# A change to a kernel

A Trainium2 kernel in Tile. Each change is traced through the code before it is run; then its result is given, and at the end why.

## The inputs

From the reference program:

~~~python
D_MODEL = 2048
BATCH = 1
SEQ = 256
DEPTH = 1
POOL_WIDTH = D_MODEL // 4
POOL_WINDOWS = (2, 4, 8, 16)
N_POOL_GROUPS = len(POOL_WINDOWS)
POOL_GROUP = POOL_WIDTH // N_POOL_GROUPS
RWKV_WIDTH = D_MODEL - POOL_WIDTH
HEAD_SIZE = 64
N_RWKV_HEADS = RWKV_WIDTH // HEAD_SIZE
DECAY_LORA = 64
AAA_LORA = 64
GATE_LORA = 224
RWKV_IN = 3 * RWKV_WIDTH + DECAY_LORA + AAA_LORA + GATE_LORA
IN_WIDTH = POOL_WIDTH + RWKV_IN
D_FF = 5632
MACARON_WEIGHT = 0.5
N_SUBLAYERS = 3
N_MOD = 3
NORM_EPS = 1e-6
LN_X_EPS = 1e-5 * HEAD_SIZE
kernel_name = 'hybrid_pool_rwkv7_macaron_block'
_drawn_inputs = setup_inputs
def setup_inputs(seed: int = 0) -> dict:
    key = jax.random.key(seed)
    ks = jax.random.split(key, 32)
    f32 = jnp.float32
    L, D = DEPTH, D_MODEL
    def nrm(k, shape, scale):
        return jax.random.normal(k, shape, f32) * scale
    return {
        'x': nrm(ks[0], (BATCH, SEQ, D), 1.0),
        'c': nrm(ks[1], (BATCH, D), 1.0),
        'w_ada': nrm(ks[2], (L, D, N_SUBLAYERS * N_MOD * D), 0.1 * D ** -0.5),
        'b_ada': nrm(ks[3], (L, N_SUBLAYERS * N_MOD * D), 0.02),
        'norm_pre': 1.0 + nrm(ks[4], (L, N_SUBLAYERS, D), 0.05),
        'norm_post': 1.0 + nrm(ks[5], (L, N_SUBLAYERS, D), 0.05),
        'ffn1_w_gate': nrm(ks[6], (L, D, D_FF), D ** -0.5),
        'ffn1_w_up': nrm(ks[7], (L, D, D_FF), D ** -0.5),
        'ffn1_w_down': nrm(ks[8], (L, D_FF, D), D_FF ** -0.5),
        'w_in': nrm(ks[9], (L, D, IN_WIDTH), D ** -0.5),
        'mu_shift': jax.random.uniform(ks[10], (L, RWKV_IN), f32, 0.0, 1.0),
        'pool_w': nrm(ks[11], (L, N_POOL_GROUPS, POOL_GROUP, POOL_GROUP), POOL_GROUP ** -0.5),
        'pool_scale': 1.0 + nrm(ks[12], (L, POOL_WIDTH), 0.1),
        'w0': jax.random.uniform(ks[13], (L, RWKV_WIDTH), f32, -6.0, 1.0),
        'w2': nrm(ks[14], (L, DECAY_LORA, RWKV_WIDTH), 0.1 * DECAY_LORA ** -0.5),
        'a0': nrm(ks[15], (L, RWKV_WIDTH), 0.1),
        'a2': nrm(ks[16], (L, AAA_LORA, RWKV_WIDTH), 0.5 * AAA_LORA ** -0.5),
        'g2': nrm(ks[17], (L, GATE_LORA, RWKV_WIDTH), GATE_LORA ** -0.5),
        'k_k': 0.85 + nrm(ks[18], (L, RWKV_WIDTH), 0.05),
        'k_a': 1.0 + nrm(ks[19], (L, RWKV_WIDTH), 0.05),
        'r_k': nrm(ks[20], (L, N_RWKV_HEADS, HEAD_SIZE), 0.1),
        'lnx_w': 1.0 + nrm(ks[21], (L, RWKV_WIDTH), 0.05),
        'lnx_b': nrm(ks[22], (L, RWKV_WIDTH), 0.02),
        'w_out': nrm(ks[23], (L, D, D), D ** -0.5),
        'ffn2_w_gate': nrm(ks[24], (L, D, D_FF), D ** -0.5),
        'ffn2_w_up': nrm(ks[25], (L, D, D_FF), D ** -0.5),
        'ffn2_w_down': nrm(ks[26], (L, D_FF, D), D_FF ** -0.5),
    }
def setup_inputs(seed=0):
    import zlib
    import numpy as np
    out = dict(_drawn_inputs(seed))
    spreads = {}
    factors = {'w2': 8.0, 'k_k': 2.977, 'lnx_b': 5.743}
    for name, (base, spread) in spreads.items():
        noise = np.random.default_rng([zlib.crc32(name.encode()), seed]).standard_normal(out[name].shape)
        drawn = base * np.exp(spread * noise) if base else spread * noise
        out[name] = jnp.asarray(drawn.astype(out[name].dtype))
    for name, factor in factors.items():
        out[name] = (out[name] * factor).astype(out[name].dtype)
    return out
~~~

## The kernel

This version passes the check below. Parts that the changes do not touch are left out, as marked.

~~~python
# ... lines 1 to 4 stand in the diff
import concourse.tile as tile
from concourse import mybir
from concourse.bass_utils import run_bass_kernel_spmd
F32 = mybir.dt.float32
F32R = mybir.dt.float32r
AF = mybir.ActivationFunctionType
ALU = mybir.AluOpType
PSUM = bass.MemoryType.PSUM
P = 128
T = 256
D = 2048
KD = D // P
DFF = 5632
EPS = 1e-6
LN_EPS = 1e-5 * 64
FF_GROUPS = (12, 12, 12, 8)
FF_OUTER = 6
# ... lines 22 to 28 left out
NC = T // C
B = 8
LEVEL0 = B.bit_length() - 1
LOG_DECAY = -float(np.exp(-0.5))
CONST_LAYOUT = (("ident", P), ("blocks", P), ("center", C), ("tri", P), ("gmask", P),
                ("lmask", 6 * C), ("eye", C), ("recip", 4 * 16),
                ("same", P), ("bmask", C // B), ("imask", B))
def constant_pack():
    p, f = np.arange(P)[:, None], np.arange(P)[None, :]
    q, j = p % C, np.arange(C)[None, :]
    same = (p // C == f // C).astype(np.float32)
    levels = []
    for i in range(6):
        s = 1 << i
        levels.append((q == j) | ((q // (2 * s) == j // (2 * s)) & (q % (2 * s) >= s) & (j % (2 * s) < s)))
    recip = np.concatenate([1.0 / np.minimum(np.arange(1, 17), w) for w in POOL_WINDOWS])
    parts = {
        "ident": p == f,
# ... lines 47 to 51 left out
        "eye": q == j,
        "recip": np.broadcast_to(recip, (P, 64)),
        "same": p // B == f // B,
        "bmask": q // B == np.arange(C // B)[None, :],
        "imask": q % B == np.arange(B)[None, :],
    }
    return np.ascontiguousarray(np.concatenate([parts[k].astype(np.float32) for k, _ in CONST_LAYOUT], 1))
class Block:
    def __init__(self, ctx, tc, I, out):
        self.ctx, self.tc, self.nc, self.I, self.out = ctx, tc, tc.nc, I, out
        pool = lambda name, bufs, **kw: ctx.enter_context(tc.tile_pool(name=name, bufs=bufs, **kw))
# ... lines 63 to 68 stand in the diff
        return f"{s}_{self.uid}"
    def tile(self, pool, shape, dt=F32, tag=None, **kw):
        return pool.tile(shape, dt, tag=tag, name=self.name(tag), **kw)
    def constants(self):
        nc, const = self.nc, self.const
        width = sum(w for _, w in CONST_LAYOUT)
        ct = self.tile(const, [P, width], tag="consts")
        nc.sync.dma_start(ct, self.I["consts"])
        at = 0
        for key, w in CONST_LAYOUT:
            setattr(self, key, ct[:, at:at + w])
            at += w
        self.ones = self.tile(const, [P, P], tag="ones")
        nc.vector.memset(self.ones, 1.0)
        self.eps = self.tile(const, [P, 1], tag="eps")
        nc.vector.memset(self.eps, EPS)
        self.ln_eps = self.tile(const, [P, 1], tag="ln_eps")
        nc.vector.memset(self.ln_eps, LN_EPS)
    def load_columns(self, groups):
# ... lines 88 to 90 left out
        for key, ap in groups:
            n = ap.shape[0] // P
            off = 0
            while off < n:
                take = min(n - off, P - used)
                cur.append((key, ap, off, take, used))
                used += take
                off += take
                if used == P:
                    sets.append((cur, used))
                    cur, used = [], 0
        if cur:
            sets.append((cur, used))
        with self.tc.tile_pool(name="psc", bufs=2, space=PSUM) as psc, \
                self.tc.tile_pool(name="stage", bufs=2) as stage:
            for si, (items, used) in enumerate(sets):
                st = self.tile(stage, [P, P], tag="stage")
                for key, ap, off, take, at in items:
                    nc.sync.dma_start(st[at:at + take, :],
                                      ap[off * P:(off + take) * P].rearrange("(n p) -> n p", p=P))
                ps = self.tile(psc, [P, P], tag="psc")
                nc.tensor.transpose(ps[:, :used], st[:used, :], self.ident[:used, :used])
                ct = self.tile(self.const, [P, P], tag=f"cols{si}")
                nc.vector.tensor_copy(ct[:, :used], ps[:, :used])
                for key, ap, off, take, at in items:
                    self.col.setdefault(key, []).append((off, take, ct, at))
                if any(it[0] == "a0" for it in items):
                    ng = self.tile(self.const, [P, P], tag=f"ng{si}")
                    nc.vector.tensor_scalar(ng[:, :used], ct[:, :used], -1.0, None, ALU.mult)
                    for key, ap, off, take, at in items:
                        self.col.setdefault("-" + key, []).append((off, take, ng, at))
# ... lines 122 to 127 left out
        for off, take, ct, at in self.col[key]:
# ... lines 129 to 132 left out
        for off, take, ct, at in self.col[key]:
# ... lines 134 to 136 left out
    def load(self, w, kt0, nkt, c0, nc_, tag="raw", bufs=None):
        raw = self.tile(self.raws, [P, nkt, nc_], tag=tag, **({"bufs": bufs} if bufs else {}))
        self.nc.sync.dma_start(
            raw, w[kt0 * P:(kt0 + nkt) * P, c0:c0 + nc_].rearrange("(k p) c -> p k c", p=P))
        return raw
    def split(self, raw):
        nc = self.nc
        shape = list(raw.shape)
        hi = self.tile(self.split_pool, shape, F32R, tag="hi")
        lo = self.tile(self.split_pool, shape, F32R, tag="lo")
        with self.tc.high_priority():
            nc.scalar.copy(hi, raw)
            nc.vector.tensor_tensor(lo, raw, hi.bitcast(F32), ALU.subtract)
        return hi, lo
    def mm3(self, ps, hi, lo, x, start, stop):
        nc = self.nc
        nc.tensor.matmul(ps, hi, x[:, 0, :], start=start, stop=False)
        nc.tensor.matmul(ps, hi, x[:, 1, :], start=False, stop=False)
        nc.tensor.matmul(ps, lo, x[:, 0, :], start=False, stop=stop)
    def ada_begin(self, order):
# ... lines 157 to 159 left out
        self.mod = self.tile(self.const, [P, 9, KD], tag="mod")
    def ada_step(self, psum):
# ... lines 162 to 166 left out
        if k4 == 0:
            self.acc = [self.tile(self.accs, [P, 512], tag="acc") for _ in cols]
        for half in range(2):
            raws = [self.load(self.I["w_ada"], 4 * k4 + 2 * half, 2, v * D + q * 512, 512, "ada", self.ada_bufs)
                    for v, q in cols]
            for i in range(2):
                k = 4 * k4 + 2 * half + i
                ck = self.csilu[:, k:k + 1]
                for raw, acc in zip(raws, self.acc):
                    if k == 0:
                        nc.vector.tensor_scalar(acc, raw[:, i, :], ck, None, ALU.mult)
                    else:
                        nc.vector.scalar_tensor_tensor(acc, raw[:, i, :], ck, acc, ALU.mult, ALU.add)
        if k4 == 3:
            for (v, q), acc in zip(cols, self.acc):
                ps = self.tile(psum, [P, 512], tag="mm")
                for j in range(4):
                    nc.tensor.transpose(ps[:, j * P:(j + 1) * P], acc[:, j * P:(j + 1) * P], self.ident)
                m = self.mod[:, v, 4 * q:4 * q + 4]
                nc.vector.tensor_reduce(m, ps.rearrange("p (j t) -> p j t", j=4), mybir.AxisListType.X, ALU.add)
                for a, n_, ap in self.columns("b_ada", v * KD + 4 * q, 4):
                    nc.vector.tensor_tensor(m[:, a:a + n_], m[:, a:a + n_], ap, ALU.add)
# ... lines 189 to 199 left out
    def ln_exp(self, *args, **kw):
        a = self.nc.scalar.activation(*args, **kw)
        self.tc.add_manual_dep(
            a.ins, self.table.ins.name,
            mybir.DependencyInfo(mybir.DependencyClass.NoSync, mybir.DependencyReason.DATA),
            reason="activation table")
        return a
    def rsqrt(self, out, x, v, tmp, scale, bias):
        nc = self.nc
        if x is not None:
            nc.vector.tensor_scalar(v, x, scale, bias, ALU.mult, ALU.add)
        self.ln_exp(out, v, AF.Ln)
        self.ln_exp(out, out, AF.Exp, scale=-0.5)
# ... lines 213 to 218 stand in the diff
        nc.vector.tensor_tensor(block[:, 0, :], block[:, 0, :], block[:, 1, :], ALU.add)
        nc.tensor.matmul(ps, self.ones, block[:, 0, :], start=first, stop=last)
# ... lines 221 to 227 stand in the diff
        for q in range(4):
            sq = self.work()
            self.nc.scalar.activation(sq, self.xT[:, 4 * q:4 * q + 4, :], AF.Square)
            self.sums(ps, sq, q == 0, q == 3)
# ... lines 232 to 238 stand in the diff
            nc.vector.scalar_tensor_tensor(gs[:, a:a + n], self.mod[:, 3 * s + 1, 4 * q + a:4 * q + a + n], 1.0, ap,
                                           ALU.add, ALU.mult)
# ... lines 241 to 253 stand in the diff
        for a, n, ap in self.columns("norm_post", s * KD, KD):
            nc.vector.scalar_tensor_tensor(g[:, a:a + n], self.mod[:, 3 * s + 2, a:a + n], 1.0, ap,
                                           ALU.add, ALU.mult)
# ... lines 257 to 287 stand in the diff
            nc.vector.tensor_tensor(t, r, szz, ALU.mult)
            nc.vector.scalar_tensor_tensor(t, sxz, 2.0, t, ALU.mult, ALU.add)
# ... lines 290 to 300 stand in the diff
            block(q)
            for i, (w, c0, n, outs, parts) in enumerate(loads):
                raw = self.load(w, 4 * q, 4, c0, n)
                tick(q, i)
                nk = min(4, piece // n)
                if parts is not None:
                    banks = [outs() for _ in range(n // (2 * P))]
                    row = [(i * P, banks[i // 2][:, i % 2, :], i % 2 == 0, i % 2 == 1) for i in range(n // P)]
                else:
                    row = outs
                for pc in range(0, 4, nk):
                    hi, lo = self.split(raw[:, pc:pc + nk, :])
                    for off, ps, first, last in row:
                        for k in range(nk):
                            kt = 4 * q + pc + k
                            cs = slice(off, off + P)
                            start, stop = (pc + k == 0, pc + k == 3) if parts is not None else (kt == 0, kt == KD - 1)
                            self.mm3(ps, hi[:, k, cs], lo[:, k, cs], self.hT[:, kt], first and start, last and stop)
                if parts is not None:
                    for i, ps in enumerate(banks):
                        part = parts[:, 2 * i:2 * i + 2, :]
                        if q == 0:
                            nc.scalar.copy(part, ps)
                        else:
                            nc.vector.tensor_tensor(part, part, ps, ALU.add)
    def ffn(self, wg, wu, wd, every, mm, actp, block, outer_tick, spill, post_begin):
        nc = self.nc
        chunk = 0
        def tick(more=True):
            nonlocal chunk
            chunk += 1
            if more and chunk % every == 0:
                self.ada_step(mm)
        def act(gate, up):
            nonlocal last
            s = self.tile(actp, [P, T], tag="silu", bufs=2)
            last = nc.scalar.activation(s, gate, AF.Silu)
            nc.vector.tensor_tensor(s, s, up, ALU.mult)
            a = self.tile(actp, [P, 2, T], F32R, tag="act")
            nc.scalar.copy(a[:, 0, :], s)
            nc.vector.tensor_tensor(a[:, 1, :], s, a[:, 0, :].bitcast(F32), ALU.subtract)
            acts.append(a)
        last = None
        acts = []
        pss = [[self.tile(mm, [P, 2, T], tag="mm") for _ in range(FF_OUTER // 2)] for _ in range(2)]
        pick = lambda which, f: pss[which][f // 2][:, f % 2, :]
        loads = []
        for f in range(0, FF_OUTER, 4):
            for which, w in enumerate((wg, wu)):
                n = min(4, FF_OUTER - f)
                loads.append((w, f * P, n * P, [(i * P, pick(which, f + i), i % 2 == 0, i % 2 == 1)
                                                for i in range(n)], None))
        for f in range(0, spill, 2):
            for which, w in enumerate((wg, wu)):
                part = 2 * f + 2 * which
                loads.append((w, (FF_OUTER + f) * P, 2 * P, lambda: self.tile(mm, [P, 2, T], tag="mm"),
                              self.yT[:, part:part + 2, :]))
        self.outer(loads, block, outer_tick, 1024)
        for f in range(FF_OUTER):
            act(pick(0, f), pick(1, f))
        for f in range(spill):
            at = 2 * (f - f % 2) + f % 2
            act(self.yT[:, at, :], self.yT[:, at + 2, :])
        f0 = 0
        for gi, n in enumerate(FF_GROUPS):
            for f in range(f0 if gi else FF_OUTER + spill, f0 + n, 2):
                pss = []
                for w in (wg, wu):
                    ps = [self.tile(mm, [P, 2, T], tag="mm")[:, 0, :] for _ in range(2)]
                    pss.append(ps)
                    for kc in range(2):
                        raw = self.load(w, 8 * kc, 8, f * P, 2 * P)
                        tick()
                        for pc in range(2):
                            hi, lo = self.split(raw[:, 4 * pc:4 * pc + 4, :])
                            for c in range(2):
                                for k in range(4):
                                    kt = 8 * kc + 4 * pc + k
                                    cs = slice(c * P, (c + 1) * P)
                                    self.mm3(ps[c], hi[:, k, cs], lo[:, k, cs], self.hT[:, kt],
# ... lines 381 to 410 stand in the diff
        nc = self.nc
        with self.tc.tile_pool(name="psx", bufs=4, space=PSUM) as psx:
            for tt in range(2):
                raw = self.load(self.I["x"], tt, 1, 0, D)[:, 0, :]
                for q in range(4):
                    ps = self.tile(psx, [P, 512], tag="psx")
                    for j in range(4):
                        nc.tensor.transpose(ps[:, j * P:(j + 1) * P], raw[:, (4 * q + j) * P:(4 * q + j + 1) * P],
# ... lines 419 to 457 stand in the diff
            self.ada_step(self.mm)
    def mixer(self, ctx):
        nc, tc, I = self.nc, self.tc, self.I
        pool = lambda name, bufs, **kw: ctx.enter_context(tc.tile_pool(name=name, bufs=bufs, **kw))
        self.chunks = 0
        self.mm = pool("mmx", 2, space=PSUM)
        self.pa = pool("pa", 1, space=PSUM)
# ... lines 465 to 470 stand in the diff
        xa = self.tile(self.w1, [P, T], tag="xa")
        xg = self.tile(self.w1, [P, 2, T], tag="xg")
        nc.vector.memset(xw[C:C + 1, :], 1.0)
        last = []
        def lora(i, ps):
            if i == 0:
                self.shift(xa, ps, "mu_shift", 36)
                last.append(nc.scalar.activation(xw[:C, :], xa[:C, :], AF.Tanh))
            else:
                key, j = (("mu_shift", 37), ("mu_tail", 0))[i - 1]
                t = self.tile(self.small, [P, T], tag="t1", bufs=4)
                self.shift(t, ps, key, j)
                last.append(nc.scalar.activation(xg[:, i - 1, :], t, AF.Sigmoid))
        state, rkv = {}, {}
        def take(which, j, ps):
            t = self.tile(self.w2p, [P, T], tag="rkv"[which], bufs=4)
            self.shift(t, ps, "mu_shift", which * NP + j)
            rkv[j, which] = t
        def stage(n):
            if n - 2 in state:
                self.rwkv_b(n - 2, state[n - 2])
            if n - 1 in state:
                self.rwkv_m(n - 1, state[n - 1])
        bank = lambda tag: self.tile(self.pa, [P, 2, T], tag=tag)
        banks = [bank(t) for t in ("sa", "ga", "pb", "zb", "sb")]
        loads = [(w_in, lora0, 352, [(0, banks[0][:, 0, :], True, False), (P, banks[0][:, 1, :], False, True),
                                     (352 - P, banks[1][:, 0, :], True, True)], None)]
# ... lines 498 to 504 stand in the diff
        self.xw, self.xa, self.xg = xw, xa, xg
        for i in range(2):
            for which in range(3):
                take(which, i, banks[2 + which][:, i, :])
        for g in range(NP // 2):
            lw = self.load_lora(g)
            if g:
                for which in range(3):
                    self.dense(w_in, POOL_WIDTH + which * R + g * 2 * P, 2, self.hT,
                               lambda i, ps: take(which, 2 * g + i, ps))
            for i in range(2):
                j = 2 * g + i
                stage(j)
                state[j] = self.rwkv_a(j, *(rkv[j, w] for w in range(3)), lw, i)
        stage(NP)
        stage(NP + 1)
        for h in range(2):
            self.dense(w_in, h * 2 * P, 2, self.hT, lambda i, ps: self.pool_branch(2 * h + i, ps))
        for k in range(KD):
            y = self.yT[:, k, :]
            nc.scalar.copy(self.hT[:, k, 0, :], y)
# ... lines 526 to 536 stand in the diff
        PAD = 16
        pw = self.tile(self.w2p, [P, P], tag="pool_w", bufs=1)
        nc.sync.dma_start(pw, self.I["pool_w"][i])
        work = self.tile(self.w2p, [P, 2, NC, P], tag="G", bufs=3).rearrange("p a c t -> p (a c t)")
        u, *s = [work[:, n * (PAD + T):(n + 1) * (PAD + T)] for n in range(3)]
        for t in [u] + s:
            nc.vector.memset(t[:, :PAD], 0.0)
        nc.scalar.copy(u[:, PAD:], ps)
        cur, step = u, 1
        while step < win:
            nxt = s[0] if cur is not s[0] else s[1]
            nc.vector.tensor_tensor(nxt[:, PAD:], cur[:, PAD:], cur[:, PAD - step:PAD + T - step], ALU.add)
            cur, step = nxt, 2 * step
        pooled = s[0] if cur is not s[0] else s[1]
        head, rest = slice(PAD, PAD + 16), slice(PAD + 16, PAD + T)
        nc.vector.scalar_tensor_tensor(pooled[:, rest], cur[:, rest], 1.0 / win, u[:, rest], ALU.mult, ALU.subtract)
        nc.vector.tensor_tensor(pooled[:, head], cur[:, head], self.recip[:, i * 16:(i + 1) * 16], ALU.mult)
# ... lines 554 to 556 left out
        nc.scalar.activation(self.yT[:, i, :], po, AF.Copy, scale=self.column("pool_scale", i))
    def load_lora(self, g):
        nc, I = self.nc, self.I
        cs = slice(g * 2 * P, (g + 1) * 2 * P)
        w2 = self.tile(self.w2p, [C + 1, 2 * P], tag="lw2")
        a2 = self.tile(self.w2p, [P, 2 * P], tag="la2")
        g2 = self.tile(self.w2p, [P, 2, 2 * P], tag="lg2")
        nc.sync.dma_start(w2[:C, :], I["w2"][:, cs])
        nc.sync.dma_start(w2[C:C + 1, :], I["w0"][cs].rearrange("(n p) -> n p", n=1))
        nc.sync.dma_start(a2[C:, :], I["a2"][:, cs])
        nc.sync.dma_start(g2[:, 0, :], I["g2"][:P, cs])
        nc.vector.memset(g2[:32, 1, :], 0.0)
        nc.sync.dma_start(g2[32:, 1, :], I["g2"][P:, cs])
        return w2, a2, g2
    def rwkv_a(self, j, r, k, v, lw, i):
        nc = self.nc
        w2, a2, g2 = lw
        cs = slice(i * P, (i + 1) * P)
        hs = (slice(0, C), slice(C, P))
        t1 = lambda: self.tile(self.small, [P, T], tag="t1", bufs=4)
# ... lines 577 to 579 left out
        ps = sa()
        for tt in range(2):
            nc.tensor.matmul(ps[:, tt * P:(tt + 1) * P], self.xw[:, tt * P:(tt + 1) * P], w2[:, cs],
                             start=True, stop=True)
        nc.tensor.matmul(ps[:, T:], a2[C:, cs], self.xa[C:, :], start=True, stop=True)
        e = self.tile(self.w2p, [P, 2 * T], tag="sig", bufs=1)
        self.ln_exp(e[:, :T], ps[:, :T], AF.Exp, scale=-1.0)
        self.ln_exp(e[:, T:], ps[:, T:], AF.Exp, scale=-1.0, bias=self.column("-a0", j))
        self.ln_exp(e, e, AF.Ln, bias=1.0)
        self.ln_exp(e, e, AF.Exp, scale=-1.0)
# ... lines 590 to 592 left out
        nc.scalar.activation(sq, k, AF.Square, scale=k_k)
        ps = sa()
        L, ns = ps[:, :T], ps[:, T:]
        for tt in range(2):
# ... lines 597 to 602 left out
        self.ln_exp(Wi, L, AF.Exp, scale=-1.0)
# ... lines 604 to 609 left out
        nc.scalar.activation(kp, a, AF.Identity, bias=self.column("1-k_a", j), scale=self.column("k_a", j))
# ... lines 611 to 620 left out
        G = self.tile(self.w2p, [P, 2, NC, P], tag="G", bufs=3)
# ... lines 622 to 634 left out
        ps = sa()[:, :T]
        nc.tensor.matmul(ps, self.blocks, rk, start=True, stop=True)
# ... lines 637 to 639 left out
    def rwkv_m(self, j, st):
# ... lines 641 to 645 left out
        zb = lambda: self.tile(self.pa, [P, 512], tag="zb")
# ... lines 647 to 657 left out
        ps = pb()[:, :NC * B * B]
        nc.tensor.matmul(ps, self.same, dg.rearrange("p c s t -> p (c s t)"), start=True, stop=True)
        ps = ps.rearrange("p (c s t) -> p c s t", c=NC, s=B)
        x = self.tile(self.w1, [P, NC, B], tag="x")
        nc.vector.tensor_copy(x, self.imask.unsqueeze(1).broadcast_to([P, NC, B]))
        for s_ in range(B - 1):
            n = B - 1 - s_
            tmp = self.tile(self.w1, [P, NC, B], tag="xt")
# ... lines 666 to 670 left out
        ps = ch(pb()[:, :T])
# ... lines 672 to 695 left out
        ps = pb()[:, :NC * H].rearrange("p (c t) -> p c t", c=NC)
# ... lines 697 to 701 left out
        ps = zb()[:, :NC * H].rearrange("p (c t) -> p c t", c=NC)
# ... lines 703 to 708 left out
        ps = ch(pb()[:, :T])
# ... lines 710 to 720 left out
        ps = zb().rearrange("p (c t) -> p c t", c=NC)
# ... lines 722 to 725 left out
    def rwkv_b(self, j, st):
# ... lines 727 to 729 left out
        sb = lambda n: self.tile(self.pa, [P, 512], tag="sb")[:, :n]
        t2 = lambda: self.tile(self.w2p, [P, T], tag="t2", bufs=3)
        yp = self.tile(self.pa, [P, 512], tag="y")[:, :T]
        for c in range(NC):
            ps = sb(C)
            for h in range(2):
                q = hs[1 - h] if c == 0 else slice(0, P)
                nc.tensor.matmul(ps[hs[h]], G[q, h, c, :C], S0[q, c, h, :], start=True, stop=True)
            rh = self.tile(self.w2p, [P, C], tag="rh")
            nc.scalar.copy(rh, ps)
            ps = sb(C)
            for h in range(2):
                nc.tensor.matmul(ps[hs[h]], X[hs[h], c], rh[hs[h]], start=True, stop=True)
            nc.scalar.copy(SV[hs[0], c, 0, :], ps[hs[0]])
            nc.vector.tensor_copy(SV[hs[1], c, 1, :], ps[hs[1]])
            if c < NC - 1:
                ps = sb(C)
                for h in range(2):
                    nc.tensor.matmul(ps[hs[h]], bt[:, c, hs[h]], SV[:, c, h, :], start=True, stop=True)
                for h in range(2):
                    if c == 0:
                        nc.scalar.copy(S0[hs[h], 1, h, :], ps[hs[h]])
                    else:
                        nc.vector.scalar_tensor_tensor(S0[hs[h], c + 1, h, :], S0[hs[h], c, h, :],
                                                       W[hs[h], c, :], ps[hs[h]], ALU.mult, ALU.add)
            ts = slice(c * C, (c + 1) * C)
# ... lines 756 to 760 left out
        nc.scalar.activation(sq, yp, AF.Square)
        ps = sb(T)
        nc.tensor.matmul(ps, self.blocks, sq, start=True, stop=True)
        var, inv = t2(), t2()
        self.rsqrt(inv, ps, var, sq, 1.0 / C, LN_EPS)
        nc.vector.scalar_tensor_tensor(inv, yp, self.column("lnx_w", j), inv, ALU.mult, ALU.mult)
        nc.vector.scalar_tensor_tensor(inv, inv, self.column("lnx_b", j), st["bv"], ALU.add, ALU.add)
        ps = sb(T)
        for kt in range(2):
            nc.tensor.matmul(ps, st["g2"][:, kt, st["cs"]], self.xg[:, kt, :], start=kt == 0, stop=kt == 1)
        nc.vector.tensor_tensor(self.yT[:, 4 + j, :], inv, ps, ALU.mult)
    def vectors(self):
        I = self.I
        return [("norm_pre", I["norm_pre"]), ("norm_post", I["norm_post"]), ("c", I["c"]),
                ("pool_scale", I["pool_scale"]), ("k_k", I["k_k"]),
                ("b_ada", I["b_ada"]), ("a0", I["a0"]), ("k_a", I["k_a"]), ("r_k", I["r_k"]),
                ("lnx_w", I["lnx_w"]), ("lnx_b", I["lnx_b"]), ("mu_shift", I["mu_shift"][:38 * P]),
                ("mu_tail", I["mu_shift"][RWKV_IN - P:])]
    def begin(self):
        nc = self.nc
        self.xT = self.tile(self.big, [P, KD, T], tag="xT")
        self.yT = self.tile(self.big, [P, KD, T], tag="yT")
        self.hT = self.tile(self.big, [P, KD, 2, T], F32R, tag="hT")
        self.load_columns(self.vectors())
        self.csilu = self.tile(self.const, [P, KD], tag="csilu")
        for a, n, ap in self.columns("c", 0, KD):
            self.use_ln_exp([nc.scalar.activation(self.csilu[:, a:a + n], ap, AF.Silu)])
        self.load_x()
    def phase(self, ctx, raws, split, ada_bufs):
        tc = self.tc
# ... lines 791 to 807 stand in the diff
                    self.ada_step(mm)
                self.pre_block(0, q)
            def outer_tick(q, i):
                if i % 2 == 0 and q < 3:
                    self.ada_step(mm)
            self.ffn(I["ffn1_w_gate"], I["ffn1_w_up"], I["ffn1_w_down"], 3, mm, actp, block, outer_tick, FF_SPILL,
                     lambda banks: (self.ada_finish(5, mm), self.post_begin(0, 0.5, banks)))
            self.post_end(True)
        with ExitStack() as ph:
            self.phase(ph, 2, 4, 2)
# ... lines 818 to 831 stand in the diff
FLAT = {"c", "b_ada", "norm_pre", "norm_post", "mu_shift", "pool_scale", "w0", "a0", "k_k", "k_a", "r_k",
        "lnx_w", "lnx_b"}
def host_layout(inputs):
    arrays = {}
    for n in NAMES:
        a = np.asarray(inputs[n])[0]
        arrays[n] = np.ascontiguousarray(a.reshape(-1) if n in FLAT else a)
    arrays["consts"] = constant_pack()
    return arrays
def kernel(**inputs):
    arrays = host_layout(inputs)
    nc = bacc.Bacc("TRN2", target_bir_lowering=False, num_devices=1)
    I = {n: nc.dram_tensor(f"in_{n}_dram", a.shape, F32, kind="ExternalInput").ap() for n, a in arrays.items()}
    out = nc.dram_tensor("out_0_dram", (T, D), F32, kind="ExternalOutput").ap()
    with tile.TileContext(nc) as tc, ExitStack() as ctx:
        Block(ctx, tc, I, out).run()
    r = run_bass_kernel_spmd(nc, [{f"in_{n}_dram": a for n, a in arrays.items()}], core_ids=[0])
    return np.asarray(r.results[0]["out_0_dram"]).reshape(1, T, D)
~~~

## The check

Each version is built for the chip and then run in the instruction-level simulator with its race detector on. The run must end, and the outputs must be finite and agree with the reference within bounds. A version can fail by a data race, a semaphore race, a deadlock, NaN or inf, wrong values, a read of memory that it has not written, or a refusal by the build. The simulator fills memory that was never written with NaN and refuses most reads of bytes that still belong to an earlier tile. Tile gives a tile its slot at its first write; tiles of one tag take their slots in the order in which the code first writes them, while other ready work may be reordered; a deadlock over slots is found when the kernel is built. The race detector takes semaphore waits and drains, with what follows from them, as order. Queue order serves between TensorE's matmuls and transposes, except in the row-tile case below; on another engine it does not order a compute instruction's write after an earlier compute instruction's read, whatever the distance. It also counts as data races, when nothing orders them, two engines on one PSUM bank and 32-partition quadrant, reads included; two matmuls from different row tiles of one tiling mode into one bank and quadrant; and two Pool instructions in which different Q7 cores both read or both write the same 16 partitions, the cores being counted from each operand's start partition. A wait on an engine's compute instruction covers its earlier compute instructions. Most reads of SBUF or PSUM bytes last written under another tensor's name are refused, padding included.

## Change 1, to the kernel above

~~~diff
--- before.py
+++ after.py
@@ -1,4 +1,5 @@
 from contextlib import ExitStack
+from itertools import cycle
 import numpy as np
 import concourse.bacc as bacc
 import concourse.bass as bass
@@ -63,6 +64,7 @@
         self.const = pool("const", 1)
         self.big = pool("big", 1)
         self.accs = pool("accs", 2)
+        self.small = pool("small", 2)
         self.uid = 0
     def name(self, s):
         self.uid += 1
@@ -213,6 +215,14 @@
         nc.scalar.activation(tmp, out, AF.Square)
         nc.vector.scalar_tensor_tensor(tmp, v, -0.5, tmp, ALU.mult, ALU.mult)
         nc.vector.scalar_tensor_tensor(out, tmp, 1.5, out, ALU.add, ALU.mult)
+    def rsqrt_now(self, out, x, v, tmp, scale, bias):
+        nc = self.nc
+        self.ln_exp(out, x, AF.Ln, scale=scale, bias=bias)
+        nc.vector.tensor_scalar(v, x, -0.5 * scale, -0.5 * EPS, ALU.mult, ALU.add)
+        self.ln_exp(out, out, AF.Exp, scale=-0.5)
+        nc.vector.tensor_tensor(tmp, v, out, ALU.mult)
+        nc.vector.tensor_tensor(tmp, tmp, out, ALU.mult)
+        nc.vector.scalar_tensor_tensor(out, tmp, 1.5, out, ALU.add, ALU.mult)
     def sums(self, ps, block, first, last):
         nc = self.nc
         nc.vector.tensor_tensor(block[:, :2, :], block[:, :2, :], block[:, 2:, :], ALU.add)
@@ -221,7 +231,7 @@
     def rstd(self, ss, key):
         r = self.tile(self.const, [P, T], tag=key)
         v, tmp = (self.tile(self.small, [P, T], tag="t1", bufs=4) for _ in range(2))
-        self.rsqrt(r, ss, v, tmp, 1.0 / D, EPS)
+        self.rsqrt_now(r, ss, v, tmp, 1.0 / D, self.eps)
         return r
     def pre_begin(self, psum):
         ps = self.tile(psum, [P, 512], tag="mm")[:, :T]
@@ -232,7 +242,7 @@
         self.sxx = self.tile(self.const, [P, T], tag="sxx")
         self.nc.scalar.copy(self.sxx, ps)
         self.pre_r = self.rstd(self.sxx, "rpre")
-    def pre_block(self, s, q):
+    def pre_block(self, s, q, n=4):
         nc = self.nc
         gs = self.tile(self.small, [P, 4], tag="gs")
         for a, n, ap in self.columns("norm_pre", s * KD + 4 * q, 4):
@@ -241,13 +251,19 @@
         t = self.work()
         for i in range(4):
             nc.scalar.activation(t[:, i, :], self.xT[:, 4 * q + i, :], AF.Copy, scale=gs[:, i:i + 1])
-        nc.vector.tensor_tensor(t, t, self.pre_r.unsqueeze(1).broadcast_to([P, 4, T]), ALU.mult)
         for i in range(4):
+            if i % n == 0:
+                nc.vector.tensor_tensor(t[:, i:i + n, :], t[:, i:i + n, :],
+                                        self.pre_r.unsqueeze(1).broadcast_to([P, n, T]), ALU.mult)
             k = 4 * q + i
             sh = self.mod[:, 3 * s, k:k + 1]
             nc.scalar.activation(self.hT[:, k, 0, :], t[:, i, :], AF.Identity, bias=sh)
             nc.vector.scalar_tensor_tensor(self.hT[:, k, 1, :], t[:, i, :], sh, self.hT[:, k, 0, :].bitcast(F32),
                                            ALU.add, ALU.subtract)
+    def next_block(self, s, q):
+        n = 4 if q else 1
+        self.post_update(q, n)
+        self.pre_block(s, q, n)
     def post_begin(self, s, weight, banks):
         nc = self.nc
         g = self.tile(self.small, [P, KD], tag="gpost")
@@ -257,31 +273,51 @@
         if weight != 1.0:
             nc.vector.tensor_scalar(g, g, weight, None, ALU.mult)
         self.post_g, self.post_s = g, banks
+    def post_sums(self, tiles, first=False, last=False):
+        for ps, t in zip(self.post_s, tiles):
+            self.nc.tensor.matmul(ps, self.ones, t, start=first, stop=last)
     def post_block(self, q):
         nc = self.nc
-        n = 1 if q == 3 else 4
-        for k in range(4 * q, 4 * q + 4, n):
-            y, x = self.yT[:, k:k + n, :], self.xT[:, k:k + n, :]
-            first, last = k == 0, k == KD - n
-            for i in range(3):
-                if i == 1:
-                    for j in range(n):
-                        nc.scalar.activation(y[:, j, :], y[:, j, :], AF.Copy, scale=self.post_g[:, k + j:k + j + 1])
-                    if len(self.post_s) == 1:
-                        break
-                w = self.work()[:, :n, :]
-                if i == 1:
-                    nc.vector.tensor_tensor(w, x, y, ALU.mult)
-                else:
-                    nc.scalar.activation(w, y, AF.Square)
-                ps = self.post_s[i]
-                if n == 4:
-                    self.sums(ps, w, first, False)
-                else:
-                    nc.tensor.matmul(ps, self.ones, w[:, 0, :], start=False, stop=last)
+        qs = slice(4 * q, 4 * q + 4)
+        y, x = self.yT[:, qs, :], self.xT[:, qs, :]
+        tiles = []
+        for i in range(len(self.post_s)):
+            w = self.work()
+            if i == 1:
+                nc.vector.tensor_tensor(w, x, y, ALU.mult)
+            else:
+                nc.scalar.activation(w, y, AF.Square)
+            if i == 0:
+                for j in range(4):
+                    nc.scalar.activation(y[:, j, :], y[:, j, :], AF.Copy, scale=self.post_g[:, 4 * q + j:4 * q + j + 1])
+            t = self.sum()
+            nc.vector.tensor_tensor(w[:, :2, :], w[:, :2, :], w[:, 2:, :], ALU.add)
+            nc.vector.tensor_tensor(t, w[:, 0, :], w[:, 1, :], ALU.add)
+            tiles.append(t)
+        return lambda: self.post_sums(tiles, first=q == 0)
+    def post_tile(self, k, y=None):
+        nc = self.nc
+        g = self.post_g[:, k:k + 1]
+        if y is None:
+            y = self.yT[:, k, :]
+        tiles = [self.sum() for _ in self.post_s]
+        nc.scalar.activation(tiles[0], y, AF.Square)
+        if len(tiles) > 1:
+            nc.vector.scalar_tensor_tensor(tiles[1], y, g, self.xT[:, k, :], ALU.mult, ALU.mult)
+            nc.scalar.activation(tiles[2], y, AF.Square, scale=g)
+        nc.scalar.activation(self.yT[:, k, :], y, AF.Copy, scale=g)
+        return tiles
+    def post_last(self, third, fourth):
+        for i, ps in enumerate(self.post_s):
+            self.nc.tensor.matmul(ps, self.ones, third[i], start=False, stop=False)
+            self.nc.tensor.matmul(ps, self.ones, fourth[i], start=False, stop=True)
+    def post_pair(self, a, b):
+        for t, u in zip(a, b):
+            self.nc.vector.tensor_tensor(t, t, u, ALU.add)
+        return a
     def post_end(self, more):
         nc = self.nc
-        r = self.rstd(self.post_s[0], "rpost")
+        r = self.rpost = self.rstd(self.post_s[0], "rpost")
         if more:
             sxz, szz = self.post_s[1:]
             t = self.tile(self.small, [P, T], tag="t1", bufs=4)
@@ -290,11 +326,15 @@
             nc.vector.tensor_tensor(t, t, r, ALU.mult)
             nc.vector.tensor_tensor(self.sxx, self.sxx, t, ALU.add)
             self.pre_r = self.rstd(self.sxx, "rpre")
-        rb = r.unsqueeze(1).broadcast_to([P, 4, T])
-        for q in range(4):
-            qs = slice(4 * q, 4 * q + 4)
-            nc.vector.tensor_tensor(self.yT[:, qs, :], self.yT[:, qs, :], rb, ALU.mult)
-            nc.vector.tensor_tensor(self.xT[:, qs, :], self.xT[:, qs, :], self.yT[:, qs, :], ALU.add)
+    def post_update(self, q, n):
+        nc = self.nc
+        for op in (ALU.mult, ALU.add):
+            for k in range(4 * q, 4 * q + 4, n):
+                y, x = self.yT[:, k:k + n, :], self.xT[:, k:k + n, :]
+                if op == ALU.mult:
+                    nc.vector.tensor_tensor(y, y, self.rpost.unsqueeze(1).broadcast_to([P, n, T]), op)
+                else:
+                    nc.vector.tensor_tensor(x, x, y, op)
     def outer(self, loads, block, tick, piece):
         nc = self.nc
         for q in range(4):
@@ -381,30 +421,51 @@
                                              kt == 0, kt == KD - 1)
                 for c in range(2):
                     act(pss[0][c], pss[1][c])
-            if gi == len(FF_GROUPS) - 1:
+            final = gi == len(FF_GROUPS) - 1
+            pending = lambda: None
+            if final:
                 self.use_ln_exp([last])
                 post_begin([self.tile(mm, [P, 512], tag="mm")[:, :T] for _ in range(3)])
             for cb in range(4):
                 ps = [self.tile(mm, [P, 2, T], tag="mm")[:, 0, :] for _ in range(4)]
-                for kc in range(n // 4):
-                    raw = self.load(wd, f0 + 4 * kc, 4, cb * 512, 512)
-                    tick(gi < len(FF_GROUPS) - 1)
-                    for pc in range(2):
-                        hi, lo = self.split(raw[:, 2 * pc:2 * pc + 2, :])
-                        for c in range(4):
-                            for k in range(2):
-                                kt = 4 * kc + 2 * pc + k
-                                cs = slice(c * P, (c + 1) * P)
-                                self.mm3(ps[c], hi[:, k, cs], lo[:, k, cs], acts[kt],
-                                         kt == 0, kt == n - 1)
-                for c in range(4):
+                def take(c):
                     y = self.yT[:, 4 * cb + c, :]
                     if gi == 0:
                         nc.vector.tensor_copy(y, ps[c])
                     else:
                         nc.vector.tensor_tensor(y, y, ps[c], ALU.add)
-                if gi == len(FF_GROUPS) - 1:
-                    self.post_block(cb)
+                done = []
+                for kc in range(n // 4):
+                    raw = self.load(wd, f0 + 4 * kc, 4, cb * 512, 512)
+                    tick(not final)
+                    end = final and cb == 3 and kc == n // 4 - 1
+                    parts = [(pc, self.split(raw[:, 2 * pc:2 * pc + 2, :])) for pc in range(2)]
+                    for group in ([parts] * 4 if end else [[p] for p in parts]):
+                        for c in ([len(done)] if end else range(4)):
+                            for pc, (hi, lo) in group:
+                                for k in range(2):
+                                    kt = 4 * kc + 2 * pc + k
+                                    cs = slice(c * P, (c + 1) * P)
+                                    self.mm3(ps[c], hi[:, k, cs], lo[:, k, cs], acts[kt],
+                                             kt == 0, kt == n - 1)
+                        if end:
+                            if c == 2:
+                                self.post_sums(done[0])
+                            take(c)
+                            done.append(self.post_tile(4 * cb + c))
+                            if c == 1:
+                                done[0] = self.post_pair(*done)
+                    if kc == 0:
+                        pending()
+                if not final:
+                    for c in range(4):
+                        take(c)
+                elif cb < 3:
+                    for c in range(4):
+                        take(c)
+                    pending = self.post_block(cb)
+                else:
+                    self.post_last(done[2], done[3])
             f0 += n
             acts = []
     def load_x(self):
@@ -419,39 +480,57 @@
                                             self.ident)
                     nc.vector.tensor_copy(self.xT[:, 4 * q:4 * q + 4, tt * P:(tt + 1) * P],
                                           ps.rearrange("p (j t) -> p j t", j=4))
-    def store_x(self):
-        nc = self.nc
-        with self.tc.tile_pool(name="psx2", bufs=4, space=PSUM) as psx:
-            outs = [self.tile(self.raws, [P, D], tag="raw") for _ in range(2)]
-            for q in range(4):
-                for tt in range(2):
-                    ps = self.tile(psx, [P, 512], tag="psx")
-                    for j in range(4):
-                        nc.tensor.transpose(ps[:, j * P:(j + 1) * P],
-                                            self.xT[:, 4 * q + j, tt * P:(tt + 1) * P], self.ident)
-                    o = outs[tt][:, q * 512:(q + 1) * 512]
-                    nc.scalar.copy(o, ps)
-                    nc.sync.dma_start(self.out[tt * P:(tt + 1) * P, q * 512:(q + 1) * 512], o)
+    def store_x(self, mm):
+        nc = self.nc
+        outs = [self.tile(self.raws, [P, D], tag="raw") for _ in range(2)]
+        for q in range(4):
+            self.post_update(q, 2)
+            for tt in range(2):
+                ps = self.tile(mm, [P, 512], tag="mm")
+                for j in range(4):
+                    nc.tensor.transpose(ps[:, j * P:(j + 1) * P],
+                                        self.xT[:, 4 * q + j, tt * P:(tt + 1) * P], self.ident)
+                o = outs[tt][:, q * 512:(q + 1) * 512]
+                nc.scalar.copy(o, ps)
+                nc.sync.dma_start(self.out[tt * P:(tt + 1) * P, q * 512:(q + 1) * 512], o)
     def shift(self, out, ps, key, i):
         nc = self.nc
         nc.scalar.activation(out, ps, AF.Copy, scale=self.column("1-" + key, i))
         nc.vector.scalar_tensor_tensor(out[:, 1:], ps[:, :T - 1], self.column(key, i), out[:, 1:],
                                        ALU.mult, ALU.add)
-    def dense(self, w, c0, n, x, cb):
-        ps = self.tile(self.mm, [P, 2, T], tag="mm")
+    def dense(self, w, c0, n, x, cb, mid=lambda: None, banks=None):
+        if banks is None:
+            both = self.tile(self.mm, [P, 2, T], tag="mm")
+            ps = [both[:, c, :] for c in range(n)]
+        else:
+            ps = banks
         for kc in range(2):
             raw = self.load(w, 8 * kc, 8, c0, n * P)
             self.tick()
+            if kc:
+                mid()
+            tail = []
             for pc in range(4):
-                hi, lo = self.split(raw[:, 2 * pc:2 * pc + 2, :])
+                parts = self.split(raw[:, 2 * pc:2 * pc + 2, :])
+                if banks is not None and kc == 1 and pc >= 2:
+                    tail.append((pc, parts))
+                    continue
                 for c in range(n):
-                    for k in range(2):
-                        kt = 8 * kc + 2 * pc + k
-                        cs = slice(c * P, (c + 1) * P)
-                        self.mm3(ps[:, c, :], hi[:, k, cs], lo[:, k, cs], x[:, kt], kt == 0 and c == 0,
-                                 kt == KD - 1 and c == n - 1)
-        for c in range(n):
-            cb(c, ps[:, c, :])
+                    self.dense_piece(ps, x, kc, pc, parts, c, banks is not None, n)
+            for c in range(n if tail else 0):
+                for pc, parts in tail:
+                    self.dense_piece(ps, x, kc, pc, parts, c, True, n)
+                cb(c, ps[c])
+        if banks is None:
+            for c in range(n):
+                cb(c, ps[c])
+    def dense_piece(self, ps, x, kc, pc, parts, c, own, n):
+        hi, lo = parts
+        for k in range(2):
+            kt = 8 * kc + 2 * pc + k
+            cs = slice(c * P, (c + 1) * P)
+            self.mm3(ps[c], hi[:, k, cs], lo[:, k, cs], x[:, kt], kt == 0 and (own or c == 0),
+                     kt == KD - 1 and (own or c == n - 1))
     def tick(self):
         self.chunks += 1
         if self.chunks % 4 == 0 and self.ada_pos < 8 * 8:
@@ -465,6 +544,8 @@
         self.w1 = pool("w1", 1)
         self.w2p = pool("w2p", 2)
         self.work = lambda: self.tile(self.w2p, [P, 4, T], tag="G", bufs=3)
+        tags = cycle("rkv")
+        self.sum = lambda: self.tile(self.w2p, [P, T], tag=next(tags), bufs=4)
         w_in = I["w_in"]
         lora0 = POOL_WIDTH + 3 * R
         xw = self.tile(self.w1, [C + 1, T], tag="xw")
@@ -498,7 +579,7 @@
         for which in range(3):
             loads.append((w_in, POOL_WIDTH + which * R, 2 * P,
                           [(i * P, banks[2 + which][:, i, :], i == 0, i == 1) for i in range(2)], None))
-        self.outer(loads, lambda q: self.pre_block(1, q), lambda q, i: self.tick(), 512)
+        self.outer(loads, lambda q: self.next_block(1, q), lambda q, i: self.tick(), 512)
         for i in range(3):
             lora(i, banks[i // 2][:, i % 2, :])
         self.use_ln_exp(last)
@@ -526,11 +607,20 @@
             nc.vector.tensor_tensor(self.hT[:, k, 1, :], y, self.hT[:, k, 0, :].bitcast(F32), ALU.subtract)
         self.ada_finish(8, self.mm)
         self.post_begin(1, 1.0, [bank(t)[:, 0, :] for t in ("sa", "ga", "pb")])
-        for q in range(8):
+        pending = lambda: None
+        done = []
+        def tail(i, ps):
+            done.append(self.post_tile(KD - 2 + i, ps))
+        for q in range(7):
             self.dense(I["w_out"], q * 2 * P, 2, self.hT,
-                       lambda i, ps: nc.scalar.copy(self.yT[:, 2 * q + i, :], ps))
+                       lambda i, ps: nc.scalar.copy(self.yT[:, 2 * q + i, :], ps), pending)
+            pending = lambda: None
             if q % 2:
-                self.post_block(q // 2)
+                pending = self.post_block(q // 2)
+        pair = self.post_pair(*[self.post_tile(KD - 4 + i) for i in range(2)])
+        self.dense(I["w_out"], 7 * 2 * P, 2, self.hT, tail, lambda: self.post_sums(pair),
+                   [bank(t)[:, 0, :] for t in ("zb", "sb")])
+        self.post_last(*done)
         self.post_end(True)
     def pool_branch(self, i, ps):
         nc, win = self.nc, POOL_WINDOWS[i]
@@ -791,17 +881,20 @@
         self.ada_bufs = ada_bufs
         self.raws = ctx.enter_context(tc.tile_pool(name=self.name("raws"), bufs=raws))
         self.split_pool = ctx.enter_context(tc.tile_pool(name=self.name("split"), bufs=split))
-        self.small = ctx.enter_context(tc.tile_pool(name=self.name("small"), bufs=2))
-        self.work = lambda: self.tile(self.small, [P, 4, T], tag="work", bufs=2)
+    def work_pool(self, ctx):
+        pool = ctx.enter_context(self.tc.tile_pool(name=self.name("work"), bufs=2))
+        self.work = lambda: self.tile(pool, [P, 4, T], tag="work")
+        self.sum = lambda: self.tile(pool, [P, T], tag="sum", bufs=6)
     def run(self):
         I, tc = self.I, self.tc
         self.constants()
         with ExitStack() as ph:
             self.phase(ph, 4, 4, 4)
+            self.work_pool(ph)
             self.begin()
             self.ada_begin((1, 0, 2, 4, 3, 5, 7, 6, 8))
             mm = ph.enter_context(tc.tile_pool(name="mm1", bufs=8, space=PSUM))
-            actp = ph.enter_context(tc.tile_pool(name="act1", bufs=15))
+            actp = ph.enter_context(tc.tile_pool(name="act1", bufs=14))
             self.pre_begin(mm)
             def block(q):
                 while self.ada_pos < 4 * (q + 1):
@@ -818,14 +911,13 @@
             self.mixer(ph)
         with ExitStack() as ph:
             self.phase(ph, 4, 4, 4)
+            self.work_pool(ph)
             mm = ph.enter_context(tc.tile_pool(name="mm2", bufs=8, space=PSUM))
-            actp = ph.enter_context(tc.tile_pool(name="act2", bufs=15))
-            self.ffn(I["ffn2_w_gate"], I["ffn2_w_up"], I["ffn2_w_down"], 12, mm, actp, lambda q: self.pre_block(2, q), lambda q, i: None, 0,
+            actp = ph.enter_context(tc.tile_pool(name="act2", bufs=14))
+            self.ffn(I["ffn2_w_gate"], I["ffn2_w_up"], I["ffn2_w_down"], 12, mm, actp, lambda q: self.next_block(2, q), lambda q, i: None, 0,
                      lambda banks: (self.ada_finish(9, mm), self.post_begin(2, 0.5, banks[:1])))
             self.post_end(False)
-        with ExitStack() as ph:
-            self.phase(ph, 4, 4, 4)
-            self.store_x()
+            self.store_x(mm)
 NAMES = ("x", "c", "w_ada", "b_ada", "norm_pre", "norm_post", "ffn1_w_gate", "ffn1_w_up", "ffn1_w_down",
          "w_in", "mu_shift", "pool_w", "pool_scale", "w0", "w2", "a0", "a2", "g2", "k_k", "k_a", "r_k",
          "lnx_w", "lnx_b", "w_out", "ffn2_w_gate", "ffn2_w_up", "ffn2_w_down")
~~~

### Trace

1. Hunks in order.
 - `cycle` is imported.
 - Pool `small` moves from `phase` to the constructor.
 - `rsqrt_now` is added, and `rstd` calls it with `self.eps`.
 - `pre_block` takes `n`. `next_block` is new.
 - `post_block` now returns a deferred matmul closure. `post_sums`, `post_tile`, `post_pair` and `post_last` are new, using tiles from `self.sum`.
 - `post_end` loses its update loop; `post_update` takes it over.
 - The `ffn` down projection is regrouped, with `pending`, `done` and tag `mm`.
 - `store_x(mm)` uses the FFN's banks.
 - `dense` gains `mid`, `banks` and `dense_piece`.
 - `mixer` gets sum tags r, k, v; its last dense uses banks zb and sb.
 - `work_pool` adds tag `sum` with 6 slots; the act pools go from 15 to 14.

2. `rsqrt_now`. `self.ln_exp(out, x, AF.Ln, scale=scale, bias=bias)` gives ln(x/D + eps). `v` becomes -0.5(x/D + EPS) and `out` becomes exp(-0.5 ln). `tmp = v*out*out`, then `(tmp + 1.5)*out`, which is the Newton step. `self.eps` is [P, 1], memset in `constants` to the same EPS. `x` is `sxx` in SBUF or `post_s[0]` in PSUM. `tensor_scalar` has one tensor input, so the one-PSUM-input limit for VectorE holds. ScalarE and VectorE both read that bank, and Tile serializes two engines on one bank. Values agree.

3. Is `post_block` still the same sum? At i=0 the square is of raw `y`, then `y` is scaled by g in place. At i=1 `x*y` uses the scaled y, and i=2 squares the scaled y. That is the old order. With one bank the loop ends after i=0, with the scaling done. The two adds reduce four columns to one in `t`, and the matmul of `ones` with `t` is left to the closure. `q` and `tiles` are locals of that call, so no late binding arises.

4. `post_tile`. `tiles[0]` is y², `tiles[1]` is y·g·x, `tiles[2]` is (g·y)², and only then is `yT[:, k, :]` written with g·y. With `y=ps`, VectorE reads one PSUM operand and xT from SBUF, which is legal. Every sum tile is wholly written before its matmul.

5. FFN final group, n=8, so kc is 0, 1.
 - cb=0: both chunks run over four banks; `take` runs; block 0 sets `pending`.
 - cb=1: after kc=0, `pending()` issues with `first=True`. cb=2 issues block 1; cb=3 issues block 2 after kc=0.
 - cb=3, kc=1: `end` is true, and groups are `[parts] * 4`. `[len(done)]` is evaluated per group: 0, 1, 2, 3. Each c runs kt=4..7, stopping at 7; kt=0..3 ran in kc=0.
 - After c=1, `done[0]` is the pair 12+13. At c=2 `post_sums(done[0])` issues. Finally `post_last(done[2], done[3])` adds 14 and 15 and stops.
 - Columns: 0-11 by blocks, 12-13 by the pair, 14 and 15 singly. Each is counted once.

6. Can tag `mm` deadlock on its 8 slots? `post_s` tiles get their first write in cb=1, after cb=1's four banks. First-write order is cb0 (4), cb1 (4), post_s (3), cb2 (4), cb3 (4). cb0's banks are released by `take`, which precedes cb1 and depends on nothing later. Live then: 4+3=7. cb2 needs four: one free plus cb1's, released by its takes. cb3 is alike. `ada_step` cannot enter, since `tick(not final)` passes False. In the last phase only one post bank is ever written. No cycle.

7. Tag `sum`, 6 slots with three per call. Block q's three are read by `pending` before block q+1 is written. In cb=3, tiles 12 and 13 take six, block 2's having been read at kc=0. Tile 13's three end at `post_pair`, serving tile 14. Tile 12's three end at the c=2 `post_sums`, issued ahead of `post_tile(15)`. Tiles 14 and 15 fill six until `post_last`. No wait points forward.

8. Mixer `dense`. Without banks, `start` is `kt == 0 and c == 0` on a shared bank: the Trainium skill says `first_mm` clears a bank's bits, so column group c=1 then overwrites at its own first matmul. This matches the old arguments. With banks, each c owns a bank, so `own` starts both. kc=0 runs pieces 0..3; kc=1 runs 0, 1, holds 2, 3 in `tail`, then finishes c=0 and calls `cb`, then c=1. kt 0..15 each run once per c; stop falls on kt=15. `tail` holds two hi and two lo slots of four. Sound.

9. Mixer sums. `pending` from q=1, 3, 5 issues in q=2, 4, 6. q=6 writes columns 12 and 13; the pair is formed then, and `mid` issues it in q=7. `tail` writes 14 and 15 from zb and sb. Each of r, k, v has four slots against at most four uses (12, 13, 14, 15). `post_s` lies in sa, ga, pb, distinct from zb and sb; PSUM is 2+6=8 banks, as before. `post_s` first-writes happen after the recurrence tiles of those tags have been read.

10. Deferred update: can `yT` be overwritten before `post_update` reads it? In the mixer, `outer` calls `next_block(1, q)` for all q=0..3 before `rwkv_b` or `pool_branch` writes yT, and all its loads have `parts` None. In ffn2 spill is 0, so yT is not a parts buffer, and its first write other than `post_update`'s own is `take` at gi=0, after `outer`. `rpost` and `pre_r` are rewritten only by later `rstd` calls. `post_end(True)` uses only sums and `sxx`, so it does not need the updated x. `post_block` later reads an updated xT. `store_x` calls `post_update(q, 2)` before transposing those same four columns.

11. In `pre_block` the loop over `self.columns` rebinds `n` to its run length, 4 here, so the multiply fires at i=0 only and covers all four columns, also when called with n=1. `post_update` covers four columns for n=1, 2, 4. Every `self.work` and `self.sum` is set in its phase before use: `work_pool` runs before `begin` and `ffn`, and the mixer sets its own.

12. Space in phase 1, bytes per partition.
 - const: consts 1232×4=4928, ones 512, eps pair 64, three column sets 1536, `ng` 512, one unseen derived tile assumed 512, csilu 64, mod 576, sxx/rpre/rpost 3072; 11776.
 - big 65536; accs 4096; small t1 4096 plus gs and gpost 192.
 - raw 32768, ada 16384, split 32768, work 8192, sum 6144, act 14×2048=28672, silu 2048.
 - Total 212672, against about 212800: under 200 bytes free. Fifteen act tiles would give 214720, which explains 14. Unprinted const tiles, and any unprinted tag in `small`, could move the total, so a small risk stays.

13. Act slots: a group needs at most 12 live act tiles, all freed by its own down projection, so 14 suffice. `small` living longer adds no wait, since its `t1` tiles are released by their last readers.

14. Forecast. No fault was found in order, slots or arithmetic. The riskiest new access is the late read of yT and `rpost` in `post_update`, closed by `outer` calling `block(q)` for all four q before any other yT write. The thin SBUF margin is the main remaining doubt. A pass is expected.

Verdict before the run: it passes the check (chance of passing: 81 in 100).

### Result

The version passed the check.

## Why change 1 passed

A near version deadlocked:

~~~text
DeadlockException: Deadlock detected!
Tile gs_1328_10032 (needed by I-10033, InstTensorScalarPtr from kernel.py::249) is waiting for a slot of tag 'gs' of pool 'small' (bufs=2); all of that tag's slots are held by gs_1266_9638, gs_1296_9828.
Tile x_1567_11275 (needed by I-11276, InstTensorCopy from kernel.py::751) is waiting for a slot of tag 'x' of pool 'w1' (bufs=1); all of that tag's slots are held by x_1424_10525.
Tile hi_1278_9710 (needed by I-9712, InstTensorCopy from kernel.py::150) is waiting for a slot of tag 'hi' of pool 'split_1257' (bufs=4); all of that tag's slots are held by hi_1269_9656, hi_1271_9669, hi_1273_9682, hi_1275_9695.
[cut]
~~~

From that version to this one:

~~~diff
--- before.py
+++ after.py
@@ -456,5 +456,6 @@
                             if c == 1:
                                 done[0] = self.post_pair(*done)
-                pending()
+                    if kc == 0:
+                        pending()
                 if not final:
                     for c in range(4):
~~~

The tightest place is tag `sum` (`bufs=6`) in the first FFN's last column block, where `self.post_s` has three members, so each call takes three tiles.

On entering `cb == 3`, block 2's three tiles still wait for their matmuls. `post_tile` for column 12 takes the other three, and column 13 needs three more. The line `if kc == 0: pending()` issues block 2's matmuls first, freeing its slots. `post_pair` then frees column 13's three for column 14, and `self.post_sums(done[0])` frees column 12's for column 15.

The near version called `pending()` after the whole `kc` loop. Column 13 then needs slots held by block 2, whose matmuls follow `self.post_sums(done[0])` in code order on the same accumulating banks, while that call needs column 13 through `post_pair`. That is a cycle.

The printed message names only `gs`, `x` and `hi` and is cut before any `sum` entry. `x` belongs to the mixer's `w1`, so these waits are likely downstream of the stuck first FFN. The second FFN passes `banks[:1]`: one tile per call, at most five, so it fits either way.

The rule comes from the code and the message: a tile's slot is freed only after its last use, and when all of a tag's slots are held by tiles whose last readers are ordered behind the waiter, that closes a cycle.

On a chip. No chip run of this version is shown, and a pass in the simulator leaves that open.

The trace in hindsight. The forecast was right. Step 7 decided it: "block 2's having been read at kc=0" is exactly what the near version lacks, and step 5 places that call correctly. The recount agrees: 3+3 tiles at columns 12 and 13, 1232 constant columns, 212672 bytes against about 212800, and 2+6 banks.

Step 14 named the late read of yT and `rpost` as riskiest; the near run shows the `sum` slots were the tighter place. Step 12 rested on left-out lines and an assumed 512-byte derived tile; the pass settles that the build finds space. Step 6 did not count whatever `ada_finish` takes from `mm`, whose body is left out; the pass settles that for the build.

To carry over. When matmuls that read pooled tiles are deferred into a later loop, count the tag's slots at the point of issue and check that the deferred readers come before the first write needing their slots, and before any accumulation into the same bank that depends on that write.
